# A change to a kernel

A Trainium2 kernel in Tile. Each change is traced through the code before it is run; then its result is given, and at the end why.

## The inputs

From the reference program:

~~~python
D_MODEL = 1024
BATCH = 1
SEQ = 1024
DEPTH = 2
CTX_LEN = 256
GRID_W = 64
HEAD_DIM = 64
NA_HEADS = 6
NA_WIN_ROWS = 8
NA_WIN_COLS = 16
GLA_HEADS = 4
GLA_DK = 32
GLA_DV = 64
GLA_RANK = 16
GLA_GATE_NORM = 16.0
GLA_CHUNK = 64
GQA_Q_HEADS = 6
GQA_KV_HEADS = 2
GQA_REP = GQA_Q_HEADS // GQA_KV_HEADS
Q_BLOCK = 128
ROPE_THETA = 10000.0
ROPE_AXIS_PAIRS = HEAD_DIM // 4
FFN_HIDDEN = ((8 * D_MODEL + 3 * 256 - 1) // (3 * 256)) * 256
NA_W = NA_HEADS * HEAD_DIM
GLA_KW = GLA_HEADS * GLA_DK
GLA_VW = GLA_HEADS * GLA_DV
GQA_QW = GQA_Q_HEADS * HEAD_DIM
GQA_KVW = GQA_KV_HEADS * HEAD_DIM
MIX_W = NA_W + GLA_VW + GQA_QW
IN_WIDTHS = (NA_W, NA_W, NA_W, GLA_KW, GLA_KW, GLA_VW, GLA_VW, 2 * GLA_RANK, GQA_QW, GQA_KVW, GQA_KVW)
IN_COLS = sum(IN_WIDTHS)
IN_SPLITS = [int(s) for s in np.cumsum(IN_WIDTHS)[:-1]]
DEEPNORM_ALPHA = (2.0 * DEPTH) ** 0.25
DEEPNORM_BETA = (8.0 * DEPTH) ** -0.25
LN_EPS = 1e-5
RMS_EPS = 1e-6
kernel_name = 'hybrid_na_gla_gqa_dit_block'
def setup_inputs(seed: int = 0) -> dict:
    key = jax.random.key(seed)
    ks = jax.random.split(key, 20)
    def nrm(k, shape, scale):
        return jax.random.normal(k, shape, jnp.float32) * scale
    L = DEPTH
    return {
        'x': nrm(ks[0], (BATCH, SEQ, D_MODEL), 1.0),
        'c': nrm(ks[1], (BATCH, D_MODEL), 1.0),
        'ctx': nrm(ks[2], (BATCH, CTX_LEN, D_MODEL), 1.0),
        'c_ctx': nrm(ks[3], (D_MODEL,), 1.0),
        'w_ada': nrm(ks[4], (L, D_MODEL, 6 * D_MODEL), 0.5 * D_MODEL ** -0.5),
        'b_ada': nrm(ks[5], (L, 6 * D_MODEL), 0.02),
        'w_in': nrm(ks[6], (L, D_MODEL, IN_COLS), D_MODEL ** -0.5),
        'na_rpb': nrm(ks[7], (L, NA_HEADS, 2 * NA_WIN_ROWS - 1, 2 * NA_WIN_COLS - 1), 0.1),
        'gla_wa2': nrm(ks[8], (L, 2, GLA_RANK, GLA_KW), GLA_RANK ** -0.5),
        'gla_ba': nrm(ks[9], (L, 2, GLA_KW), 0.02),
        'gla_norm_w': 1.0 + nrm(ks[10], (L, GLA_DV), 0.05),
        'gqa_qnorm_w': 1.0 + nrm(ks[11], (L, HEAD_DIM), 0.05),
        'gqa_knorm_w': 1.0 + nrm(ks[12], (L, HEAD_DIM), 0.05),
        'w_out': nrm(ks[13], (L, MIX_W, D_MODEL), DEEPNORM_BETA * MIX_W ** -0.5),
        'ln1_g': 1.0 + nrm(ks[14], (L, D_MODEL), 0.05),
        'ln1_b': nrm(ks[15], (L, D_MODEL), 0.02),
        'w_ffn_in': nrm(ks[16], (L, D_MODEL, 2 * FFN_HIDDEN), D_MODEL ** -0.5),
        'w_ffn_out': nrm(ks[17], (L, FFN_HIDDEN, D_MODEL), DEEPNORM_BETA * FFN_HIDDEN ** -0.5),
        'ln2_g': 1.0 + nrm(ks[18], (L, D_MODEL), 0.05),
        'ln2_b': nrm(ks[19], (L, D_MODEL), 0.02),
    }
def setup_inputs(seed=0):
    import zlib
    import numpy as np
    out = dict(_drawn_inputs(seed))
    spreads = {}
    factors = {'ctx': 6.248,
     'c_ctx': 3.201,
     'b_ada': 5.595,
     'na_rpb': 64.0,
     'gla_wa2': 7.341,
     'gla_ba': 35.387,
     'gla_norm_w': 8.0,
     'gqa_qnorm_w': 8.0,
     'gqa_knorm_w': 8.0}
    for name, (base, spread) in spreads.items():
        noise = np.random.default_rng([zlib.crc32(name.encode()), seed]).standard_normal(out[name].shape)
        drawn = base * np.exp(spread * noise) if base else spread * noise
        out[name] = jnp.asarray(drawn.astype(out[name].dtype))
    for name, factor in factors.items():
        out[name] = (out[name] * factor).astype(out[name].dtype)
    return out
~~~

## The kernel

This version passes the check below. Parts that the changes do not touch are left out, as marked.

~~~python
from contextlib import ExitStack
import concourse.bass as bass
import concourse.tile as tile
from concourse import mybir
from concourse._compat import with_exitstack
F32 = mybir.dt.float32
F32R = mybir.dt.float32r
U32 = mybir.dt.uint32
I32 = mybir.dt.int32
AF = mybir.ActivationFunctionType
ALU = mybir.AluOpType
AX = mybir.AxisListType
PSUM = bass.MemoryType.PSUM
NOSYNC = mybir.DependencyInfo(mybir.DependencyClass.NoSync, mybir.DependencyReason.DATA)
DRAM = bass.MemoryType.DRAM
P = 128
NL = 2
D = 1024
KT = 8
SEQ = 1024
CTX = 256
NT = SEQ + CTX
FF = 2816
NFF = FF // P
ALPHA = (2.0 * NL) ** 0.25
LN_EPS = 1e-5
RMS_EPS = 1e-6
NEG = -3.0e38
FULL = ((0, 512), (512, 512), (1024, 256))
LAT = ((0, 512), (512, 512))
# ... lines 31 to 37 stand in the diff
def body(ctx: ExitStack, tc, xT, cT, w_ada, w_in, nbias, wa2, w_out, w_fi, w_fo, vecs, cc, consts, ropes, gmask, out):
    nc = tc.nc
    act, dve, pool, pe = nc.scalar, nc.vector, nc.gpsimd, nc.tensor
    const = ctx.enter_context(tc.tile_pool(name="const", bufs=1))
    slots = ctx.enter_context(tc.tile_pool(name="slots", bufs=NSLOT))
    wp = ctx.enter_context(tc.tile_pool(name="wp", bufs=2))
    tmp = ctx.enter_context(tc.tile_pool(name="tmp", bufs=4))
    small = ctx.enter_context(tc.tile_pool(name="small", bufs=4))
    mod_p = ctx.enter_context(tc.tile_pool(name="modp", bufs=1))
# ... lines 47 to 50 left out
    spool = ctx.enter_context(tc.tile_pool(name="spool", bufs=3))
    apool = ctx.enter_context(tc.tile_pool(name="apool", bufs=2))
    dram = ctx.enter_context(tc.tile_pool(name="dram", bufs=1, space=DRAM))
    def slot(dt=F32, name="sl"):
        return slots.tile([P, NT], dt, tag="s", name=name)
    def t512(name="t5"):
        return tmp.tile([P, 512], F32, tag="t5", name=name)
# ... lines 58 to 61 left out
    def bank_x(name):
        return ps_x.tile([P, 512], F32, tag="x", name=name)
    def bank_a(name):
        return ps_a.tile([P, 512], F32, tag="a", name=name)
    def f(ap):
        return ap.bitcast(F32)
    cst = const.tile([P, NC_], F32, name="cst")
    nc.sync.dma_start(cst, consts)
    ident = cst[:, C_ID:C_ID + P]
# ... lines 71 to 76 left out
    ones = const.tile([P, P], F32, name="ones")
# ... lines 78 to 102 left out
        sb = t512("adasb")
# ... lines 104 to 107 left out
        c0 = V_BADA + part * KT + half * 4
# ... lines 109 to 114 left out
        ps = bank_p("adaps")
# ... lines 116 to 125 left out
    def ada_tick(n):
        for (l, part, half, k, raw) in ada_run:
# ... lines 128 to 133 left out
        for _ in range(n):
            if ada_todo:
                l, part, half, k = ada_todo.pop(0)
                col = part * D + half * 512
                raw = apool.tile([P, 512], F32, tag="ada", name="adaw")
                nc.sync.dma_start(raw, w_ada[l, k * P:(k + 1) * P, col:col + 512])
                ada_run.append((l, part, half, k, raw))
    def ada_flush():
        while ada_todo or ada_run:
            ada_tick(2)
# ... lines 144 to 148 left out
    def modvec(l, which, gcol=None, bcol=None, gl=None):
        A = mod_p.tile([P, KT, 2], F32, name=f"mA{l}{which}")
        B = mod_p.tile([P, KT, 2], F32, name=f"mB{l}{which}")
# ... lines 152 to 166 left out
    def modulate(uh, ul, src, kt, l, which, t0, n, lo_eng):
        A, B = mvec[l, which]
# ... lines 169 to 171 left out
        act.copy(uh[kt][:, t0:t0 + n], u[:, :n])
        lo_eng.tensor_tensor(out=ul[kt][:, t0:t0 + n], in0=u[:, :n], in1=f(uh[kt][:, t0:t0 + n]), op=ALU.subtract)
    def wunit(src, nk, cols):
        raw = wp.tile([P, 1024], F32, tag="raw", name="wraw", bufs=2)
        hi = wp.tile([P, 1024], F32R, tag="whi", name="whi")
        lo = wp.tile([P, 1024], F32R, tag="wlo", name="wlo")
        n = nk * cols
        r3 = raw[:, :n].rearrange("p (k c) -> p k c", k=nk)
        nc.sync.dma_start(r3, src.rearrange("(k p) c -> p k c", p=P))
# ... lines 181 to 186 stand in the diff
        if permuted and t0 < SEQ:
            def pick(t):
                return t[:, 0:SEQ].rearrange("p (r g c) -> p g r c", g=8, r=16)[:, t0 // P:(t0 + n) // P]
            o = o.rearrange("p (g r c) -> p g r c", r=16, c=8)
        else:
            def pick(t):
                return t[:, t0:t0 + n]
        for k in range(nk):
            a, b = wh[:, k, c0:c0 + cn], wl[:, k, c0:c0 + cn]
            r, q = pick(xh[k]), pick(xl[k])
            pe.matmul(o, lhsT=a, rhs=r, start=(k == 0), stop=False)
            pe.matmul(o, lhsT=a, rhs=q, start=False, stop=False)
            pe.matmul(o, lhsT=b, rhs=r, start=False, stop=(k == nk - 1))
# ... lines 200 to 205 stand in the diff
                pace["n"] += 1
                if pace["n"] % pace["every"] == 0:
                    ada_tick(pace["steps"])
                ps = (bank_p, bank_q)[pace["n"] % 2]("mmps")
                mm3(ps, wh, wl, xh, xl, t0, n, c0, cn, permuted)
                evac(ps, t0, n, c0 // P)
    def rsqrt_cols(src, n, eps):
# ... lines 213 to 218 left out
        for _ in range(3):
            dve.tensor_tensor(out=t, in0=y, in1=y, op=ALU.mult)
            dve.scalar_tensor_tensor(out=t, in0=t, scalar=-0.5, in1=v, op0=ALU.mult, op1=ALU.mult)
            dve.scalar_tensor_tensor(out=y, in0=t, scalar=1.5, in1=y, op0=ALU.add, op1=ALU.mult)
        return y
    def fsum(src, n):
        ps = bank_x("fs")
        for kt in range(KT):
            q = kt % 4
            pe.matmul(ps[32 * q:32 * q + 32, :n], lhsT=ones[:, 0:32], rhs=src(kt), start=(kt < 4), stop=(kt >= 4))
        sb = t512("fssb")
        act.copy(sb[:, :n], ps[:, :n])
        return sb
    NPOOL = 3
    def layer_norm(z, t0, n, consume):
        sl = slice(t0, t0 + n)
        nb = n // P
        sb = fsum(lambda kt: z[kt][:, sl], n)
        mps = bank_x("mean")
        pe.matmul(mps[:, :n], lhsT=onesm, rhs=sb[:, :n], start=True, stop=True)
        msb = t512("meansb")
        act.copy(msb[:, :n], mps[:, :n])
        for kt in range(KT):
            if kt >= KT - NPOOL:
                pool.tensor_tensor(out=z[kt][:, sl], in0=z[kt][:, sl], in1=msb[:, :n], op=ALU.subtract)
            else:
                dve.tensor_tensor(out=z[kt][:, sl], in0=z[kt][:, sl], in1=mps[:, :n], op=ALU.subtract)
        def sq(kt):
            q = t512("lnsq")
            act.activation(q[:, :n], z[kt][:, sl], AF.Square)
            return q[:, :n]
        sb = fsum(sq, n)
        vps = bank_x("var")
        for b in range(nb):
            pe.matmul(vps[:, b:b + 1], lhsT=sb[:, b * P:(b + 1) * P], rhs=onesm[:, 0:1], start=True, stop=True)
        y = rsqrt_cols(vps[:, :nb], nb, LN_EPS)
        rps = bank_x("rstd")
        for b in range(nb):
            pe.matmul(rps[:, b * P:(b + 1) * P], lhsT=y[:, b:b + 1].to_broadcast([P, P]), rhs=ident,
                      start=True, stop=True)
        rsb = t512("rstdsb")
        act.copy(rsb[:, :n], rps[:, :n])
        for kt in range(KT):
            if kt >= KT - NPOOL:
                pool.tensor_tensor(out=z[kt][:, sl], in0=z[kt][:, sl], in1=rsb[:, :n], op=ALU.mult)
            else:
                dve.tensor_tensor(out=z[kt][:, sl], in0=z[kt][:, sl], in1=rps[:, :n], op=ALU.mult)
            consume(kt, sl)
    def rms_cols(src, tcs):
        ps = bank_x("msq")
        nb = 0
        for (t0, n) in tcs:
            sq = t512("sq")
            act.activation(sq[:, :n], src[:, t0:t0 + n], AF.Square)
            for b in range(n // P):
                pe.matmul(ps[:, 2 * nb:2 * nb + 2], lhsT=sq[:, b * P:(b + 1) * P], rhs=blk1[:, 0:P:64],
                          start=True, stop=True)
                nb += 1
        return rsqrt_cols(ps[:, :2 * nb], 2 * nb, RMS_EPS)
    def rms_rows(y, b0, n):
        ps = bank_x("rmsr")
        for b in range(n // P):
            for e in range(2):
                c = 2 * (b0 + b) + e
                pe.matmul(ps[64 * e:64 * e + 64, b * P:(b + 1) * P], lhsT=y[:, c:c + 1].to_broadcast([P, 64]),
                          rhs=ident, start=True, stop=True)
        return ps
    def gate(ins, after):
        if after is not None:
            tc.add_manual_dep(ins.ins, after.ins.name, NOSYNC, reason="buffers in order of use")
        return ins
    def max_rows(mx, nb, Q2):
# ... lines 291 to 294 left out
        ps = bank_x("nmT")
        pe.transpose(ps[:2 * nb, :P], nm[:, :2 * nb], ident)
        sb = small.tile([P, P], F32, tag="nmsb", name="nmsb", bufs=2)
        act.copy(sb[:2 * nb, :], ps[:2 * nb, :P])
        for i in range(2):
            nc.sync.dma_start(f(Q2[64 + i:65 + i, 0:nb * P]), sb[i * nb:(i + 1) * nb, :])
    def scoresT(ps, n, Kd, K2, k0, Qs, Q2, q0):
# ... lines 302 to 331 stand in the diff
    one_sb = slot(F32R, "one_sb")
# ... lines 333 to 338 stand in the diff
            ada_now(0, part, half)
    modvec(0, 0)
    uh = [slot(F32R, f"uh{k}") for k in range(KT)]
    ul = [slot(F32R, f"ul{k}") for k in range(KT)]
    for kt in range(KT):
        xk = slot(F32, "xk")
        nc.sync.dma_start(xk[:, 0:SEQ], xT[kt * P:(kt + 1) * P, :])
        nc.sync.dma_start(xk[:, SEQ:NT], cT[kt * P:(kt + 1) * P, :])
        for (t0, n) in FULL:
            modulate(uh, ul, xk[:, t0:t0 + n], kt, 0, 0, t0, n, dve)
    for l in range(NL):
        last = l == NL - 1
        V = vec[l]
        TOK = LAT if last else FULL
        CT = ((1024, 256),)
        def win(c0, n):
            return w_in[l, :, c0:c0 + n]
        def evac_copy(dst, scale=1.0):
            def ev(ps, t0, n, _):
                if scale == 1.0:
                    act.copy(dst[:, t0:t0 + n], ps[:, :n])
                else:
                    act.activation(dst[:, t0:t0 + n], ps[:, :n], AF.Copy, scale=scale)
            return ev
# ... lines 363 to 371 stand in the diff
        wa = t512("wa")
        dve.memset(wa[0:32, 0:2 * P], 0.0)
        for e in range(2):
            nc.sync.dma_start(wa[16 * e:16 * e + 16, e * P:(e + 1) * P], wa2[l, e])
        for e in range(2):
            a = slot(F32, f"dec{e}")
            for (t0, n) in FULL:
# ... lines 379 to 395 left out
        A = [slots.tile([P, 10, 2, 64], F32, tag="s", name=f"A{i}") for i in range(2)]
# ... lines 397 to 402 left out
        def a_mm(p, ga, gb, xk_):
            ps = bank_a("aps")
            rows = slice(64 * p, 64 * p + 64)
# ... lines 406 to 414 left out
        for i, t0, n in xt:
# ... lines 416 to 446 left out
        def put(i, t0, n, src, scale=1.0):
            hi = spool.tile([P, 512], F32R, tag="hl", name="sphi")
            lo = spool.tile([P, 512], F32R, tag="hl", name="splo")
# ... lines 450 to 471 left out
        def vg(g):
            return Vg[g // 5][:, g % 5]
        NCH = 20
        tot = [small.tile([P, NCH], F32, tag=f"gtot{p}", name="gtot", bufs=1) for p in range(2)]
        FH = [slot(F32, f"FH{p}") for p in range(2)]
        for e, (src, t_) in enumerate(((Fd, 63), (Hd, 0))):
# ... lines 478 to 484 left out
        for e, src in enumerate((Gd, Jd)):
            kd = slot(F32, "kdt")
            for g0, g1 in ((0, 4), (4, 8), (8, 10)):
                pt = bank_a("kdp")
# ... lines 489 to 493 left out
        S = []
        for p in range(2):
# ... lines 496 to 499 left out
            for par in range(2):
                for g0, g1 in ((0, 8), (8, 10)):
                    pt = bank_a("inc")
                    for g in range(g0, g1):
                        for e in range(2):
                            for hh in range(2):
                                h, r0 = 2 * p + hh, 64 * e + 32 * hh
# ... lines 507 to 509 left out
                    for e in range(2):
# ... lines 511 to 516 left out
                        for a0, a1 in runs:
                            b0 = 0 if (e == 0 and par == 1 and a0 == 9) else a0 + d
                            for hh in range(2):
                                r0 = 64 * e + 32 * hh
                                act.copy(St[1 - par][r0:r0 + 32, b0:b0 + a1 - a0, hh * 64:hh * 64 + 64],
                                         pt[r0:r0 + 32, (a0 - g0) * 64:(a1 - g0) * 64].rearrange("p (g c) -> p g c", c=64))
            for i in range(1, NCH - 1):
                for e in range(2):
                    c, nx = order[e][i], order[e][i + 1]
                    d_ = slice(64 * e, 64 * e + 64)
                    cur = St[nx % 2][d_, nx // 2, :]
                    dve.scalar_tensor_tensor(out=cur, in0=St[c % 2][d_, c // 2, :], scalar=tot[p][d_, c:c + 1], in1=cur,
                                             op0=ALU.mult, op1=ALU.add)
        gg = [slot(F32, f"gg{i}") for i in range(2)]
# ... lines 531 to 565 stand in the diff
        nc.sync.dma_start(sinT, ropes[1])
        def norm_rope(i, wcol):
            def ev(ps, t0, n, _):
                src, sq = t512("gsrc"), t512("gsq")
                act.activation(src[:, :n], ps[:, :n], AF.Copy, scale=wcol)
# ... lines 571 to 576 left out
                if t0 < SEQ:
                    sl = slice(t0, t0 + n)
# ... lines 579 to 582 left out
                    pool.tensor_tensor(out=src[:, :n], in0=src[:, :n], in1=cosT[:, sl], op=ALU.mult)
                    dve.tensor_tensor(out=src[:, :n], in0=src[:, :n], in1=r2[:, :n], op=ALU.add)
                rr = rms_rows(y, 0, n)
                dve.tensor_tensor(out=src[:, :n], in0=src[:, :n], in1=rr[:, :n], op=ALU.mult)
                put(i, t0, n, src[:, :n])
            return ev
# ... lines 589 to 608 stand in the diff
            return last_b.get(h - AHEAD, first_a.get(h - 1))
        def load_k(i, e, after):
            Kd, K2 = slot(F32R, "Kd"), slot(F32R, "K2")
            for a in range(2):
                gate(nc.sync.dma_start(f(Kd[64 * a:64 * a + 64, :]), sp[l][i][0][64 * e:64 * e + 64, :]), after)
            gate(nc.sync.dma_start(f(K2[0:64, :]), sp[l][i][1][64 * e:64 * e + 64, :]), after)
            nc.sync.dma_start(f(K2[64:66, :]), onerow)
            return Kd, K2
        def load_q(i, e, after):
            Qs, Q2 = slot(F32R, "Qs"), slot(F32R, "Q2")
            for a in range(2):
# ... lines 620 to 636 stand in the diff
                q2 = Qs[:, j * P:(j + 1) * P]
                sc_ = bank_p("sctx")
                ins = pe.matmul(sc_[:, :256], lhsT=q2, rhs=Kd[:, SEQ:NT], start=True, stop=True)
                first_a.setdefault(h, ins)
                if j >= 8:
                    dve.tensor_reduce(out=mx[:, j:j + 1], in_=sc_[:, :256], axis=AX.X, op=ALU.max)
                    yield
                    continue
                dve.tensor_reduce(out=mc[:, j:j + 1], in_=sc_[:, :256], axis=AX.X, op=ALU.max)
                g0, g1 = max(0, j - 1), min(7, j + 1) + 1
                n = (g1 - g0) * P
                sl_ = bank_p("slat")
                pe.matmul(sl_[:, :n], lhsT=q2, rhs=Kd[:, g0 * P:g1 * P], start=True, stop=True)
                b0 = 384 if j == 0 else (640 if j == 7 else 0)
                dve.tensor_tensor_reduce(out=sl_[:, :n], in0=sl_[:, :n], in1=B[:, b0:b0 + n], scale=1.0,
# ... lines 652 to 658 stand in the diff
            return (o[:, 0:SEQ].rearrange("p (r g c) -> p g r c", g=8, c=8)[:, q0 // P:(q0 + n) // P],
                    lambda t: t.rearrange("p (g r c) -> p g r c", r=16, c=8))
# ... lines 661 to 673 stand in the diff
                    first_b.setdefault(h, ins)
                    act.activation(pt[:, i], ps, AF.Exp)
                for i, (q0, n) in enumerate(QUADS):
                    pe.matmul(av[64 * i:64 * i + 64, :], lhsT=V(kb), rhs=pt[:, i], start=(kb == 8), stop=False)
                pts.append(pt)
# ... lines 679 to 682 left out
            for g in order:
# ... lines 684 to 687 left out
                pt = tmp.tile([P, 512], F32, tag="t5", name="ptl")
# ... lines 689 to 698 left out
                for d0, c0, w in segs:
                    dve.tensor_tensor(out=pt[:, d0 * P:(d0 + w) * P], in0=ps[:, d0 * P:(d0 + w) * P],
                                      in1=BT[:, c0:c0 + w * P], op=ALU.add)
                act.activation(pt[:, :n], pt[:, :n], AF.Exp)
                pool.tensor_tensor(out=acc[:, j0 * P:j1 * P], in0=acc[:, j0 * P:j1 * P], in1=pt[:, :n], op=ALU.add)
                for i in range(2):
                    a0, a1 = max(j0, 4 * i), min(j1, 4 * i + 4)
                    if a0 < a1:
# ... lines 707 to 727 stand in the diff
                gkv[kv] = load_k(S_GK, kv, after)
# ... lines 729 to 735 stand in the diff
            for j in range(NBQ):
                for i, (c0, n) in enumerate(FULL):
                    if j >= 8 and c0 < SEQ:
                        continue
                    ps = bank_p("gs")
                    ins = pe.matmul(ps[:, :n], lhsT=Qs[:, j * P:(j + 1) * P], rhs=Kd[:, c0:c0 + n],
                                    start=True, stop=True)
                    first_a.setdefault(6 + h, ins)
                    dve.tensor_reduce(out=m3[:, j, i:i + 1], in_=ps[:, :n], axis=AX.X, op=ALU.max)
                yield
# ... lines 746 to 763 stand in the diff
                    last_b[6 + h] = ins
                    act.activation(pt[:, i], ps, AF.Exp)
                for i, (q0, n) in enumerate(QUADS):
                    pe.matmul(av[64 * i:64 * i + 64, :], lhsT=Vk(kb), rhs=pt[:, i], start=(kb == 0), stop=(kb == 9))
                if kb:
                    for i, eng in enumerate((pool, dve)):
                        eng.tensor_tensor(out=acc[:, i], in0=(prev if kb == 1 else acc)[:, i], in1=pt[:, i],
# ... lines 771 to 791 stand in the diff
        modvec(l, 1, V_L1G, V_L1B, l)
        aGB = mod_p.tile([P, 2, KT], F32, name=f"aGB{l}")
        dve.tensor_scalar(aGB, V[:, V_L1G:V_L1G + 2 * KT].rearrange("p (a k) -> p a k", a=2), ALPHA, None, ALU.mult)
        z = []
        for kt in range(KT):
            zk = slot(F32, f"z{kt}")
# ... lines 798 to 805 left out
        for o in o_na + o_gl + o_ga:
            a, b = slot(F32R, "oh"), slot(F32R, "ol")
            split(a[:, :NQ], b[:, :NQ], o[:, :NQ])
            oh_all.append(a)
            ol_all.append(b)
        def ev_res(gate, m):
            def ev(ps, t0, n, c):
                s = 0 if t0 < SEQ else 1
                zz = z[m + c][:, t0:t0 + n]
# ... lines 815 to 821 stand in the diff
                dense(w_out[l, :, m * P:(m + 1) * P], oh_all, ol_all, grp, ev_res(2, m))
            for (t0, n) in grp:
                def consume(kt, sl, t0=t0, n=n):
                    modulate(u2h, u2l, z[kt][:, sl], kt, l, 1, t0, n, dve)
# ... lines 826 to 859 stand in the diff
                        modulate(uh, ul, z[kt][:, sl], kt, l + 1, 0, t0, n, dve)
                    (dve if last else pool).tensor_scalar(
                        z[kt][:, sl], z[kt][:, sl], V[:, V_L2G + kt:V_L2G + kt + 1],
                        V[:, V_L2B + kt:V_L2B + kt + 1], ALU.mult, ALU.add)
                    if last:
                        nc.sync.dma_start(out[kt * P:(kt + 1) * P, sl], z[kt][:, sl])
                    elif t0 < SEQ:
                        nc.sync.dma_start(xs[kt * P:(kt + 1) * P, sl], z[kt][:, sl])
                layer_norm(z, t0, n, consume2)
def constants():
    import numpy as np
    cst = np.zeros((P, NC_), np.float32)
    cst[:, C_ID:C_ID + P] = np.eye(P, dtype=np.float32)
    rot = np.zeros((P, P), np.float32)
    for h in range(2):
# ... lines 875 to 900 left out
def bias_index():
    import numpy as np
    r, rr = np.arange(16)[:, None, None, None], np.arange(16)[None, None, :, None]
# ... lines 904 to 915 left out
def kernel(x, c, ctx, c_ctx, w_ada, b_ada, w_in, na_rpb, gla_wa2, gla_ba, gla_norm_w, gqa_qnorm_w, gqa_knorm_w,
# ... lines 917 to 932 left out
    nbias = np.concatenate([tab, pad], axis=2)[:, :, bias_index()]
# ... lines 934 to 941 left out
    for name, a in ins.items():
        a = np.ascontiguousarray(a)
        arrays[f"in_{name}_dram"] = a
        args.append(nc.dram_tensor(f"in_{name}_dram", a.shape, _mybir.dt.from_np(a.dtype), kind="ExternalInput").ap())
    args.append(nc.dram_tensor("out_0_dram", (D, SEQ), F32, kind="ExternalOutput").ap())
# ... lines 947 to 950 left out
~~~

## The check

Each version is built for the chip and then run in the instruction-level simulator with its race detector on. The run must end, and the outputs must be finite and agree with the reference within bounds. A version can fail by a data race, a semaphore race, a deadlock, NaN or inf, wrong values, a read of memory that it has not written, or a refusal by the build. The simulator fills memory that was never written with NaN and refuses most reads of bytes that still belong to an earlier tile. Tile gives a tile its slot at its first write; tiles of one tag take their slots in the order in which the code first writes them, while other ready work may be reordered; a deadlock over slots is found when the kernel is built. The race detector takes semaphore waits and drains, with what follows from them, as order. Queue order serves between TensorE's matmuls and transposes, except in the row-tile case below; on another engine it does not order a compute instruction's write after an earlier compute instruction's read, whatever the distance. It also counts as data races, when nothing orders them, two engines on one PSUM bank and 32-partition quadrant, reads included; two matmuls from different row tiles of one tiling mode into one bank and quadrant; and two Pool instructions in which different Q7 cores both read or both write the same 16 partitions, the cores being counted from each operand's start partition. A wait on an engine's compute instruction covers its earlier compute instructions. Most reads of SBUF or PSUM bytes last written under another tensor's name are refused, padding included.

## Change 1, to the kernel above

~~~diff
--- before.py
+++ after.py
@@ -31,7 +31,9 @@
 HCH = (2, 2, 3, 3, 3, 3, 3, 3)
 NSLOT = 31
 LEAD = 2
+GROUPS = ((LAT[0:1], LAT[1:2], ((1024, 256),)), (LAT[0:1], ((512, 256),), ((768, 256),)))
 AHEAD = 3
+LOADAT = 3
 V_BADA, V_L1G, V_L1B, V_L2G, V_L2B, V_BA, V_GN, V_QN, V_KN, NV = 0, 48, 56, 64, 72, 80, 82, 83, 84, 85
 C_ID, C_ROT, C_BLK, C_DIAG, C_HEAD, NC_ = 0, 128, 256, 384, 448, 450
 @with_exitstack
@@ -181,6 +183,8 @@
         act.copy(hi[:, :n], raw[:, :n])
         pool.tensor_tensor(out=lo[:, :n], in0=raw[:, :n], in1=f(hi[:, :n]), op=ALU.subtract)
         return (hi[:, :n].rearrange("p (k c) -> p k c", k=nk), lo[:, :n].rearrange("p (k c) -> p k c", k=nk))
+    def w4(tag, name):
+        return wp.tile([P, 1024], F32, tag=tag, name=name)
     def mm3(ps, wh, wl, xh, xl, t0, n, c0, cn, permuted=False):
         nk = len(xh)
         o = ps[:cn, :n]
@@ -200,6 +204,13 @@
     pace = {"n": 0, "every": 1, "steps": 2}
     def dense(src, xh, xl, tcs, evac, cols=P, permuted=False):
         wh, wl = wunit(src, len(xh), cols)
+        products(wh, wl, xh, xl, tcs, evac, cols, permuted)
+    def dense_by_group(units, xh, xl, groups):
+        ws = [wunit(src, len(xh), cols) for src, _, cols in units]
+        for tcs in groups:
+            for (wh, wl), (_, evac, cols) in zip(ws, units):
+                products(wh, wl, xh, xl, tcs, evac, cols, False)
+    def products(wh, wl, xh, xl, tcs, evac, cols, permuted):
         for c0 in range(0, cols, P):
             cn = min(P, cols - c0)
             for (t0, n) in tcs:
@@ -302,30 +313,38 @@
         i = pe.matmul(ps[:, :n], lhsT=Kd[:, k0:k0 + P], rhs=Qs[:, q0:q0 + n], start=True, stop=False)
         pe.matmul(ps[:, :n], lhsT=K2[0:66, k0:k0 + P], rhs=Q2[0:66, q0:q0 + n], start=False, stop=True)
         return i
-    def finish(av, acc, quads, dst, h, view):
+    def take(av, fin, c0, n):
+        act.copy(fin[:, c0:c0 + n], av[:, :n])
+    def finish(l, h, fin, acc, cacc, dst, view):
         nat = 64 * (h % 2)
-        nb = sum(n for _, n in quads) // P
+        w = 256 if cacc is None else 320
         ps = bank_x("sums")
-        for b in range(nb):
-            pe.matmul(ps[:, b:b + 1], lhsT=acc[:, b * P:(b + 1) * P], rhs=ones[:, 0:1], start=True, stop=True)
-        ri = small.tile([P, 8], F32, tag="ri", name="ri", bufs=2)
-        dve.reciprocal(ri[:, :nb], ps[:, :nb])
-        rb = bank_x("rb")
-        asb = t512("asb")
-        b = 0
-        for i, (q0, n) in enumerate(quads):
-            rows = slice(64 * i, 64 * i + 64)
-            for k in range(n // P):
-                pe.matmul(rb[rows, k * P:(k + 1) * P], lhsT=ri[:, b:b + 1].to_broadcast([P, 64]), rhs=ident,
+        for q in range(4):
+            pe.matmul(ps[32 * q:32 * q + 32, 0:256], lhsT=ones[:, 0:32], rhs=acc[:, 256 * q:256 * q + 256],
+                      start=True, stop=True)
+        if cacc is not None:
+            for q in range(4):
+                pe.matmul(ps[32 * q:32 * q + 32, 256:320], lhsT=ones[:, 0:32], rhs=cacc[:, 64 * q:64 * q + 64],
                           start=True, stop=True)
-                b += 1
-        m = 64 * len(quads)
-        n = quads[0][1]
-        act.copy(asb[:m, :n], av[:m, :n])
-        for i, (q0, n) in enumerate(quads):
-            rows = slice(64 * i, 64 * i + 64)
-            o, src = view(dst[nat:nat + 64, :], q0, n)
-            dve.tensor_tensor(out=o, in0=src(asb[rows, :n]), in1=src(rb[rows, :n]), op=ALU.mult)
+        sb = t512("sumsb")
+        act.copy(sb[:, :w], ps[:, :w])
+        ri = small.tile([P, 20], F32, tag="ri", name="ri", bufs=2)
+        rd = rinv[l][h]
+        parts = [(0, 512, 16, 0, 0)] + ([] if cacc is None else [(1024, 128, 4, 256, 16)])
+        for c0, n, k, s0, r0 in parts:
+            nc.sync.dma_start(ri[0:64, r0:r0 + k], sb[0:P:32, s0:s0 + 16 * k])
+        nr = w // 16
+        dve.reciprocal(ri[0:64, :nr], ri[0:64, :nr])
+        for c0, n, k, s0, r0 in parts:
+            nc.sync.dma_start(rd[:, c0:c0 + 2 * n], ri[0:64, r0:r0 + k])
+            for i in range(2):
+                nc.sync.dma_start(fin[64 * i:64 * i + 64, c0 + n:c0 + 2 * n],
+                                  rd[:, c0 + n * i:c0 + n * i + n].to_broadcast([64, n]))
+            for i in range(2):
+                rows = slice(64 * i, 64 * i + 64)
+                o, src = view(dst[nat:nat + 64, :], c0 + n * i, n)
+                pool.tensor_tensor(out=o, in0=src(fin[rows, c0:c0 + n]), in1=src(fin[rows, c0 + n:c0 + 2 * n]),
+                                   op=ALU.mult)
     QUADS = ((0, 512), (512, 512))
     xs = dram.tile([D, NT], F32, name="xs")
     onerow = dram.tile([2, NT], F32, name="onerow")
@@ -333,6 +352,7 @@
     act.activation(one_sb[0:2, :], one1[0:2, :].to_broadcast([2, NT]), AF.Copy)
     nc.sync.dma_start(onerow, f(one_sb[0:2, :]))
     S_NK, S_NQ, S_GQ, S_GK = 0, 3, 6, 9
+    rinv = [[dram.tile([1, NT], F32, name=f"ri{l}_{i}") for i in range(12)] for l in range(NL)]
     sp = [[dram.tile([2, P, NT], F32, name=f"sp{l}_{i}") for i in range(10)] for l in range(NL)]
     for half in range(2):
         for part in (1, 0):
@@ -363,9 +383,9 @@
         lrT = slot(F32, "lrT")
         def ev_lr(ps, t0, n, _):
             act.copy(lrT[0:32, t0:t0 + n], ps[0:32, :n])
-        dense(win(1920, 32), uh, ul, FULL, ev_lr, cols=32)
         gk = slot(F32, "gk")
-        dense(win(1280, P), uh, ul, FULL, evac_copy(gk))
+        dense_by_group(((win(1920, 32), ev_lr, 32), (win(1280, P), evac_copy(gk), P)), uh, ul,
+                       GROUPS[0] if l else (FULL,))
         gq = slot(F32, "gq")
         dense(win(1152, P), uh, ul, TOK, evac_copy(gq, 32.0 ** -0.5))
         dec = []
@@ -531,35 +551,6 @@
         for i in range(2):
             dense(win(1664 + i * P, P), uh, ul, TOK,
                   lambda ps, t0, n, _, i=i: act.activation(gg[i][:, t0:t0 + n], ps[:, :n], AF.Silu))
-        o_gl = []
-        tokg = [(0, 8, 0, 512)] + ([] if last else [(8, 2, 1024, 128)])
-        for pr in range(2):
-            O = slot(F32, "gO")
-            o_gl.append(O)
-            for (g0, ng, t0, _) in tokg:
-                for par in range(2):
-                    ps = bank_a("ops")
-                    first = True
-                    for g in range(g0, g0 + ng):
-                        c = 2 * g + par
-                        pe.matmul(ps[:, (g - g0) * 64:(g - g0 + 1) * 64], lhsT=S[pr][par][:, g, :],
-                                  rhs=FH[pr][:, c * 64:c * 64 + 64], start=first, stop=False)
-                        first = False
-                    for g in range(g0, g0 + ng):
-                        for hh in range(2):
-                            h = 2 * pr + hh
-                            pe.matmul(ps[64 * hh:64 * hh + 64, (g - g0) * 64:(g - g0 + 1) * 64],
-                                      lhsT=vg(g)[64 * par:64 * par + 64, h * 64:(h + 1) * 64],
-                                      rhs=A[pr][64 * par:64 * par + 64, g, hh, :], start=False,
-                                      stop=(g == g0 + ng - 1))
-                    act.copy(O[:, g0 * P:(g0 + ng) * P].rearrange("p (g c t) -> p g c t", c=2, t=64)[:, :, par, :],
-                             ps[:, :ng * 64].rearrange("p (g t) -> p g t", t=64))
-            for (t0, n) in TOK:
-                sl = slice(t0, t0 + n)
-                rr = rms_rows(rms_cols(O, ((t0, n),)), 0, n)
-                dve.scalar_tensor_tensor(out=O[:, sl], in0=O[:, sl], scalar=V[:, V_GN:V_GN + 1], in1=rr[:, :n],
-                                         op0=ALU.mult, op1=ALU.mult)
-                pool.tensor_tensor(out=O[:, sl], in0=O[:, sl], in1=gg[pr][:, sl], op=ALU.mult)
         cosT = slots.tile([P, SEQ], F32, tag="s", name="cosT")
         sinT = slots.tile([P, SEQ], F32, tag="s", name="sinT")
         nc.sync.dma_start(cosT, ropes[0])
@@ -589,20 +580,39 @@
         dense(win(2336, P), uh, ul, FULL, norm_rope(S_GK, kn8[l][:, 0:1]))
         for i in range(3):
             dense(win(1952 + i * P, P), uh, ul, TOK, norm_rope(S_GQ + i, V[:, V_QN:V_QN + 1]))
-        Vt = []
-        for i in range(4):
-            vf = slot(F32, "vraw")
-            dense(win(768 + i * P if i < 3 else 2464, P), uh, ul, FULL, evac_copy(vf), permuted=(i < 3))
-            v_ = slot(F32, f"Vt{i}")
-            for g0, g1 in ((0, 4), (4, 8), (8, 10)):
-                pt = bank_x("nvt")
-                for g in range(g0, g1):
-                    pe.transpose(pt[:, (g - g0) * P:(g - g0 + 1) * P], vf[:, g * P:(g + 1) * P], ident)
-                act.copy(v_[:, g0 * P:g1 * P], pt[:, :(g1 - g0) * P])
-            Vt.append(v_)
-        ada_flush()
+        o_gl = []
+        tokg = [(0, 8, 0, 512)] + ([] if last else [(8, 2, 1024, 128)])
+        for pr in range(2):
+            O = slot(F32, "gO")
+            o_gl.append(O)
+            for (g0, ng, t0, _) in tokg:
+                for par in range(2):
+                    ps = bank_a("ops")
+                    first = True
+                    for g in range(g0, g0 + ng):
+                        c = 2 * g + par
+                        pe.matmul(ps[:, (g - g0) * 64:(g - g0 + 1) * 64], lhsT=S[pr][par][:, g, :],
+                                  rhs=FH[pr][:, c * 64:c * 64 + 64], start=first, stop=False)
+                        first = False
+                    for g in range(g0, g0 + ng):
+                        for hh in range(2):
+                            h = 2 * pr + hh
+                            pe.matmul(ps[64 * hh:64 * hh + 64, (g - g0) * 64:(g - g0 + 1) * 64],
+                                      lhsT=vg(g)[64 * par:64 * par + 64, h * 64:(h + 1) * 64],
+                                      rhs=A[pr][64 * par:64 * par + 64, g, hh, :], start=False,
+                                      stop=(g == g0 + ng - 1))
+                    act.copy(O[:, g0 * P:(g0 + ng) * P].rearrange("p (g c t) -> p g c t", c=2, t=64)[:, :, par, :],
+                             ps[:, :ng * 64].rearrange("p (g t) -> p g t", t=64))
+        def gla_norm(pr):
+            O = o_gl[pr]
+            for (t0, n) in TOK:
+                sl = slice(t0, t0 + n)
+                rr = rms_rows(rms_cols(O, ((t0, n),)), 0, n)
+                dve.scalar_tensor_tensor(out=O[:, sl], in0=O[:, sl], scalar=V[:, V_GN:V_GN + 1], in1=rr[:, :n],
+                                         op0=ALU.mult, op1=ALU.mult)
+                pool.tensor_tensor(out=O[:, sl], in0=O[:, sl], in1=gg[pr][:, sl], op=ALU.mult)
         NBQ = NQ // P
-        o_na, o_ga = [], []
+        o_na, o_ga, Vt = [], [], {}
         first_a, first_b, last_b = {}, {}, {}
         heads = {}
         def opens(h):
@@ -620,17 +630,20 @@
                 gate(nc.sync.dma_start(f(Qs[64 * a:64 * a + 64, :NQ]), sp[l][i][a][64 * e:64 * e + 64, :NQ]), after)
             gate(nc.sync.dma_start(f(Q2[0:64, :NQ]), sp[l][i][0][64 * e:64 * e + 64, :NQ]), after)
             return Qs, Q2
-        def na_a(h):
+        def na_load(h):
             pr, e = divmod(h, 2)
             after = opens(h)
             if e == 0:
                 o_na.append(slot(F32, "no"))
             Kd, K2 = load_k(S_NK + pr, e, after)
             Qs, Q2 = load_q(S_NQ + pr, e, after)
-            B = slots.tile([P, 896], F32, tag="s", name="B")
+            B = w4("raw", "B")
             BT = slots.tile([P, 896], F32, tag="s", name="BT")
-            gate(nc.sync.dma_start(B, nbias[l, h, 0]), after)
+            gate(nc.sync.dma_start(B[:, 0:896], nbias[l, h, 0]), after)
             gate(nc.sync.dma_start(BT, nbias[l, h, 1]), after)
+            heads[h] = (Kd, K2, Qs, Q2, BT, B)
+        def na_a(h):
+            Kd, K2, Qs, Q2, BT, B = heads[h]
             mx = small.tile([P, 10], F32, tag="mx", name="mx", bufs=2)
             mc = small.tile([P, 8], F32, tag="mc", name="mc", bufs=2)
             for j in range(NBQ):
@@ -652,7 +665,6 @@
                                          scalar=mc[:, j:j + 1], op0=ALU.add, op1=ALU.max, accum_out=mx[:, j:j + 1])
                 yield
             max_rows(mx[:, :NBQ], NBQ, Q2)
-            heads[h] = (Kd, K2, Qs, Q2, BT)
         def na_view(o, q0, n):
             if q0 >= SEQ:
                 return o[:, q0:q0 + n], lambda t: t
@@ -661,13 +673,13 @@
         def na_b(h):
             pr, e = divmod(h, 2)
             o = o_na[pr]
-            Kd, K2, Qs, Q2, BT = heads.pop(h)
+            Kd, K2, Qs, Q2, BT, _ = heads.pop(h)
             av = bank_a("nav")
-            acc = slots.tile([P, SEQ], F32, tag="s", name="acc")
+            acc = w4("wlo", "acc")
             V = lambda kb: Vt[pr][:, kb * P + 64 * e:kb * P + 64 * e + 64]
             pts = []
             for kb in (8, 9):
-                pt = slots.tile([P, 2, 512], F32, tag="s", name="ptc")
+                pt = w4("whi", "ptc").rearrange("p (a b) -> p a b", a=2)
                 for i, (q0, n) in enumerate(QUADS):
                     ps = bank_q("sT")
                     ins = scoresT(ps, n, Kd, K2, kb * P, Qs, Q2, q0)
@@ -707,21 +719,25 @@
                         pe.matmul(av[64 * i:64 * i + 64, (a0 - 4 * i) * P:(a1 - 4 * i) * P], lhsT=V(g),
                                   rhs=pt[:, (a0 - j0) * P:(a1 - j0) * P], start=False, stop=(g == (4 if i == 0 else 4)))
                 yield
-            finish(av, acc, QUADS, o, h, na_view)
-            if not last:
-                ctx_q(h, o, Kd, K2, Qs, Q2, V)
-        def ctx_q(h, o, Kd, K2, Qs, Q2, V):
+            fin = slot(F32, "fin")
+            take(av, fin, 0, 512)
+            cacc = None if last else ctx_q(fin, Kd, K2, Qs, Q2, V)
+            finish(l, h, fin, acc, cacc, o, na_view)
+        def ctx_q(fin, Kd, K2, Qs, Q2, V):
             av = bank_a("cav")
             pt = slots.tile([P, 3, 256], F32, tag="s", name="ptq")
             for i, kb in enumerate((8, 9)):
                 ps = bank_q("sTc")
                 scoresT(ps, 256, Kd, K2, kb * P, Qs, Q2, SEQ)
                 act.activation(pt[:, i], ps[:, :256], AF.Exp)
-                pe.matmul(av[0:64, :256], lhsT=V(kb), rhs=pt[:, i], start=(i == 0), stop=(i == 1))
+                for e in range(2):
+                    pe.matmul(av[64 * e:64 * e + 64, :P], lhsT=V(kb), rhs=pt[:, i, e * P:e * P + P],
+                              start=(i == 0), stop=(i == 1))
             pool.tensor_tensor(out=pt[:, 2], in0=pt[:, 0], in1=pt[:, 1], op=ALU.add)
-            finish(av, pt[:, 2], ((SEQ, 256),), o, h, lambda o_, q0, n: (o_[:, q0:q0 + n], lambda t: t))
+            take(av, fin, SEQ, P)
+            return pt[:, 2]
         gkv = {}
-        def ga_a(h):
+        def ga_load(h):
             kv = h // 3
             after = opens(6 + h)
             if h % 3 == 0:
@@ -729,7 +745,10 @@
             Kd, K2 = gkv[kv]
             if h % 2 == 0:
                 o_ga.append(slot(F32, "ao"))
-            Qs, Q2 = load_q(S_GQ + h // 2, h % 2, after)
+            heads[6 + h] = load_q(S_GQ + h // 2, h % 2, after)
+        def ga_a(h):
+            Qs, Q2 = heads[6 + h]
+            Kd, _ = gkv[h // 3]
             m3 = small.tile([P, 10, 3], F32, tag="m3", name="m3", bufs=2)
             if not last:
                 dve.memset(m3, NEG)
@@ -746,18 +765,17 @@
             mx = small.tile([P, 10], F32, tag="mx", name="gmx", bufs=2)
             dve.tensor_reduce(out=mx[:, :NBQ], in_=m3[:, :NBQ], axis=AX.X, op=ALU.max)
             max_rows(mx[:, :NBQ], NBQ, Q2)
-            heads[6 + h] = (Qs, Q2)
         def ga_b(h):
             kv = h // 3
             o = o_ga[h // 2]
             Kd, K2 = gkv[kv]
             Qs, Q2 = heads.pop(6 + h)
             av = bank_a("gav")
-            acc = slots.tile([P, 2, 512], F32, tag="s", name="gacc")
+            acc = w4("wlo", "gacc").rearrange("p (a b) -> p a b", a=2)
             Vk = lambda kb: Vt[3][:, kb * P + 64 * kv:kb * P + 64 * kv + 64]
             prev = None
             for kb in range(10):
-                pt = slots.tile([P, 2, 512], F32, tag="s", name="gpt")
+                pt = w4("whi", "gpt").rearrange("p (a b) -> p a b", a=2)
                 for i, (q0, n) in enumerate(QUADS):
                     ps = bank_q("gsT")
                     ins = scoresT(ps, n, Kd, K2, kb * P, Qs, Q2, q0)
@@ -771,21 +789,51 @@
                                           op=ALU.add)
                 prev = pt
                 yield
-            finish(av, acc.rearrange("p a b -> p (a b)"), QUADS, o, h,
+            fin = slot(F32, "fin")
+            take(av, fin, 0, 512)
+            cacc = None if last else ctx_q(fin, Kd, K2, Qs, Q2, Vk)
+            finish(l, 6 + h, fin, acc.rearrange("p a b -> p (a b)"), cacc, o,
                    lambda o_, q0, n: (o_[:, q0:q0 + n], lambda t: t))
-            if not last:
-                ctx_q(h, o, Kd, K2, Qs, Q2, Vk)
+        def load(i):
+            if i < 12:
+                (na_load if i < 6 else ga_load)(i if i < 6 else i - 6)
         def stage_a(i):
             return na_a(i) if i < 6 else ga_a(i - 6)
         def stage_b(i):
             return na_b(i) if i < 6 else ga_b(i - 6)
-        for i in range(LEAD):
-            for _ in stage_a(i):
+        def v_unit(i):
+            vf = slot(F32, "vraw")
+            dense(win(768 + i * P if i < 3 else 2464, P), uh, ul, FULL, evac_copy(vf), permuted=(i < 3))
+            v_ = slot(F32, f"Vt{i}")
+            for g0, g1 in ((0, 4), (4, 8), (8, 10)):
+                pt = bank_x("nvt")
+                for g in range(g0, g1):
+                    pe.transpose(pt[:, (g - g0) * P:(g - g0 + 1) * P], vf[:, g * P:(g + 1) * P], ident)
+                act.copy(v_[:, g0 * P:g1 * P], pt[:, :(g1 - g0) * P])
+            Vt[i] = v_
+        def run(g):
+            for _ in g:
                 pass
+        v_unit(0)
+        gla_norm(0)
+        load(0)
+        run(stage_a(0))
+        v_unit(1)
+        gla_norm(1)
+        v_unit(2)
+        load(1)
+        run(stage_a(1))
+        load(2)
+        v_unit(3)
+        ada_flush()
         for i in range(12):
             live = [stage_b(i)] + ([stage_a(i + LEAD)] if i + LEAD < 12 else [])
+            n = 0
             while live:
                 live = [g for g in live if next(g, 0) is None]
+                n += 1
+                if n == LOADAT:
+                    load(i + LEAD + 1)
         if not last:
             ada_later(l + 1, (1, 0, 2, 4, 3, 5))
             pace.update(every=2, steps=1)
@@ -815,7 +863,7 @@
                 dve.scalar_tensor_tensor(out=zz, in0=ps[:, :n], scalar=mod[l][:, gate, m + c, s:s + 1], in1=zz,
                                          op0=ALU.mult, op1=ALU.add)
             return ev
-        groups = ((LAT[0],), (LAT[1],)) if last else (((1024, 256), LAT[0]), (LAT[1],))
+        groups = GROUPS[l]
         u2h, u2l = oh_all, ol_all
         for grp in groups:
             for m in range(KT):
@@ -826,34 +874,38 @@
                     pool.tensor_scalar(z[kt][:, sl], z[kt][:, sl], aGB[:, 0, kt:kt + 1], aGB[:, 1, kt:kt + 1],
                                        ALU.mult, ALU.add)
                 layer_norm(z, t0, n, consume)
+        def hidden(i, tcs, sg, a_, b_):
+            def ev_g(ps, t0, n, _):
+                act.activation(sg[:, t0:t0 + n], ps[:, :n], AF.Silu)
+            def ev_h(ps, t0, n, _):
+                sl = slice(t0, t0 + n)
+                dve.tensor_tensor(out=sg[:, sl], in0=ps[:, :n], in1=sg[:, sl], op=ALU.mult)
+                act.copy(a_[:, sl], sg[:, sl])
+                dve.tensor_tensor(out=b_[:, sl], in0=sg[:, sl], in1=f(a_[:, sl]), op=ALU.subtract)
+            dense_by_group(((w_fi[l, :, i * P:(i + 1) * P], ev_g, P),
+                            (w_fi[l, :, FF + i * P:FF + (i + 1) * P], ev_h, P)), u2h, u2l, tcs)
+        def hidden_out(i0, nh, hh, hl, tcs):
+            for m in range(0, KT, 2):
+                dense(w_fo[l, i0 * P:(i0 + nh) * P, m * P:(m + 2) * P], hh, hl, tcs, ev_res(5, m), cols=256)
         i0 = 0
         for nh in HCH:
-            hh, hl = [], []
-            for i in range(i0, i0 + nh):
-                sg = slot(F32, "sg")
-                dense(w_fi[l, :, i * P:(i + 1) * P], u2h, u2l, TOK,
-                      lambda ps, t0, n, _, sg=sg: act.activation(sg[:, t0:t0 + n], ps[:, :n], AF.Silu))
-                a_, b_ = slot(F32R, "hh"), slot(F32R, "hl")
-                def ev_h(ps, t0, n, _, sg=sg, a_=a_, b_=b_):
-                    sl = slice(t0, t0 + n)
-                    dve.tensor_tensor(out=sg[:, sl], in0=ps[:, :n], in1=sg[:, sl], op=ALU.mult)
-                    act.copy(a_[:, sl], sg[:, sl])
-                    dve.tensor_tensor(out=b_[:, sl], in0=sg[:, sl], in1=f(a_[:, sl]), op=ALU.subtract)
-                dense(w_fi[l, :, FF + i * P:FF + (i + 1) * P], u2h, u2l, TOK, ev_h)
-                hh.append(a_)
-                hl.append(b_)
+            hs = [(slot(F32, "sg"), slot(F32R, "hh"), slot(F32R, "hl")) for _ in range(nh)]
+            hh, hl = [h_[1] for h_ in hs], [h_[2] for h_ in hs]
+            if i0 + nh < NFF:
+                for i in range(nh):
+                    hidden(i0 + i, groups if i0 + i == 0 else (TOK,), *hs[i])
+                hidden_out(i0, nh, hh, hl, TOK)
             i0 += nh
-            if i0 < NFF:
-                for m in range(0, KT, 2):
-                    dense(w_fo[l, (i0 - nh) * P:i0 * P, m * P:(m + 2) * P], hh, hl, TOK, ev_res(5, m), cols=256)
+        i0 -= nh
         if not last:
             ada_flush()
             modvec(l + 1, 0, V_L2G, V_L2B, l)
             uh = [slot(F32R, f"uh{k}") for k in range(KT)]
             ul = [slot(F32R, f"ul{k}") for k in range(KT)]
         for grp in groups:
-            for m in range(0, KT, 2):
-                dense(w_fo[l, (i0 - nh) * P:i0 * P, m * P:(m + 2) * P], hh, hl, grp, ev_res(5, m), cols=256)
+            for i in range(nh):
+                hidden(i0 + i, (grp,), *hs[i])
+            hidden_out(i0, nh, hh, hl, grp)
             for (t0, n) in grp:
                 def consume2(kt, sl, t0=t0, n=n):
                     if not last:
~~~

### Trace

1. Hunks in order.
- Constants: `GROUPS`, `LOADAT = 3`.
- `w4`: F32 [P,1024] tiles on the `wp` tags `raw`, `whi`, `wlo`.
- `dense` splits into `products`; `dense_by_group` holds several weight units at once.
- `take`/`finish`: sums land in four quadrants of one `x` bank, then go through `ri` [P,20], DRAM `rinv` and a broadcast into a `fin` slot; the final product moves to `pool`.
- `lrT` and `gk` are computed by group.
- GLA output moves after the ropes; V units interleave with heads; loads split from `na_a`/`ga_a`.
- `B`, `acc`, `ptc`, `gpt`, `gacc` leave the `s` tag for `wp` tags.
- `ctx_q` uses two halves of 64 rows.
- FFN: `hidden`, `hidden_out`; the last chunk runs group by group with its `hs` tiles shared by all groups.

2. Does `finish` compute the right numbers? For q = 0..3 the sums of `acc[:, 256*q:256*q+256]` fill rows 32q.. of columns 0:256. `sb[0:P:32, 0:256]` is 4×256 = 1024 elements, and `ri[0:64, 0:16]` is 64×16 = 1024, in the same linear order. The context part is 4×64 = 256 = 64×4, at columns 16:20, with nr = 320/16 = 20. Then `rd[:, 0:1024]` takes 1024 values, and half i reads `rd[:, 512*i:512*i+512]`, matching rows 64i of `av`. Context: c0 = 1024, n = 128, and `take(av, fin, SEQ, P)` fills 1024:1152 while the reciprocals fill 1152:1280. The slot is 1280 wide. Unequal DMA shapes of equal count already occur in `max_rows`. The values hold.

3. Is an accumulation broken by the second `start=True` in the `sums` bank? It clears written-bits of the quadrant but not data, as the Trainium skill's PSUM page says, and nothing accumulates into those columns later. It closes.

4. `wp` tags, two buffers each. `B`: load(0), two V units, load(1), load(2), then `v_unit(3)` needs a `raw` buffer; B1's last read is in `run(stage_a(1))`, before it, so it frees. In the loop load(i+3) at n = 3 reuses the buffer of a finished stage. `whi`: `ptc` for kb 8 and 9, two buffers; `gpt` with `prev`, two. `wlo`: one `acc` per head. `dense_by_group` takes two of each, for two units. Counts fit.

5. The product now on Pool: `pool.tensor_tensor(out=o, in0=src(fin[rows, ...` with rows 64..127 for i = 1. Cores 0-3 read partitions 64-127 there, while the accumulations on `acc` over 128 partitions have cores 4-7 read them. This head's own adds are ordered through the sums matmul and the DMA chain. The next head's `acc` adds use another buffer, and no printed line makes either wait for the other. The Trainium skill's GPSIMD page says that consecutive Pool instructions are no barrier between cores. Whether a core-pair race is left here, or Tile itself orders the two, is a doubt; it arises only when a build exists to run.

6. `s` slots in the FFN, NSLOT = 31. Live throughout: `z`, 8 tiles; `u2h, u2l = oh_all, ol_all`, filled from 3 + 2 + 3 = 8 outputs, so 16 tiles. That is 24. In a middle chunk, nh = 3: `hs[0]` first writes sg, hh, hl; sg's last access is the subtract in its own `hidden`, so it frees before long. Peak: 24 + 6 + 1 = 31. It fits exactly, with one sg at a time, although three names are created at once, because a slot is given at first write.

7. Last chunk: HCH sums to 22 = NFF, its last entry is 3, and the test `i0 + nh < NFF` is false, so nothing is computed there. The work goes to
`for i in range(nh): hidden(i0 + i, (grp,), *hs[i])`
inside `for grp in groups`. Both layers have three groups. Does sg still free early? `ev_g` writes `sg[:, t0:t0 + n]` again in groups 2 and 3 on the same tile, and a tile's release depends on all its accessors. So each sg of the chunk lives until the last group.

8. First group by hand, once the previous chunk's hh and hl have freed. Start 24. i = 0: sg0, hh0, hl0 → 27. i = 1: → 30. i = 2: sg2 → 31. `act.copy(a_[:, sl], sg[:, sl])` is the first write of hh2, slot 32; hl2 would be 33. Neither exists.

9. Could something free a slot later? `z` is needed by `ev_res` and the norm. `u2h`/`u2l` are read by `hidden` of every group, including the third. sg0 frees only after `hidden(19)` of the third group. So the question is whether that later work can overtake the blocked copy.

10. Next in code is `hidden_out`: `dense(w_fo..., hh, hl, ...)` for m = 0, 2, 4, 6. Each takes a `whi` and a `wlo` unit. The m = 0 products need hh2 at k = 2, so its weights stay held; m = 2 holds the second pair; m = 4 cannot get a `whi`. The second group's `hidden` units are later first writes of that same tag, and first writes of one tag keep code order. So they cannot overtake. Cycle: hh2 waits for a slot; slots wait for the third group's `hidden`; its weights wait for `whi`; `whi` waits for products that read hh2.

11. For layer 0 there is a further load: `uh`/`ul` (16 tiles) are first written in `consume2` of the first group while `u2h`/`u2l` still serve later groups. The earlier arrangement finished all hidden work first, so 8 + 6 + 16 = 30 fitted. This only worsens the shortage met in step 8.

12. Remaining: `GROUPS[1]` covers 0..1023 and `GROUPS[0]` covers all 1280 columns; each is a tuple of tuples as `products` needs. `gla_norm` keeps its GLA inputs alive longer in the `s` tag; part of that section is left out, so no total is formed.

13. Ranking: the slot cycle of steps 8-10 is certain, independent of schedule, and is met when the kernel is built. The Pool core overlap of step 5 is a doubt and would come only at a run. The forecast is a deadlock over the `s` slots in the last FFN chunk of layer 0: 33 tiles live against 31.

Verdict before the run: it deadlocks (chance of passing: 4 in 100).

### Result

The version deadlocked.

~~~text
DeadlockException: Deadlock detected!
Tile whi_14384 (needed by I-14387, InstTensorCopy from kernel.py::183) is waiting for a slot of tag 'whi' (without tag= or offset=, a tile's tag is its name) of pool 'wp' (bufs=2); all of that tag's slots are held by whi_14328, whi_14356.
Tile hh_14105 (needed by I-14325, InstTensorCopy from kernel.py::883) is waiting for a slot of tag 's' of pool 'slots' (bufs=31); all of that tag's slots are held by hh_14099, hh_14102, hl_14100, hl_14103, oh_7299, oh_7303, oh_7307, oh_7311, oh_7315, oh_7319, oh_7323, oh_7327, ol_7300, ol_7304, ol_7308, ol_7312, ol_7316, ol_7320, ol_7324, ol_7328, sg_14098, sg_14101, sg_14104, z0_7267, z1_7271, z2_7275, z3_7279, z4_7283, z5_7287, z6_7291, z7_7295.
Tile wraw_14571 (needed by I-14574, InstDMACopy from kernel.py::182) is waiting for a slot of tag 'raw' of pool 'wp' (bufs=2); all of that tag's slots are held by wraw_14383, wraw_14411.
If the tiles on a line above must be live at the same time, raise bufs= for their tag or give some of them another tag.
  line 999, in kernel: with _tile.TileContext(nc, schedule_with_timeline_sim=True) as tc:
~~~

## Trying a fix

Steps 8-11 found it: tag `s` lists 31 holders, among them all three `sg`, while `hh_14105` waits. Here `sg` can live per `hidden` call, and layer 0's `uh`/`ul` can reuse `u2h`/`u2l` columns already consumed. Step 5's final product moves to `dve`.

~~~diff
--- before.py
+++ after.py
@@ -344,5 +344,5 @@
                 rows = slice(64 * i, 64 * i + 64)
                 o, src = view(dst[nat:nat + 64, :], c0 + n * i, n)
-                pool.tensor_tensor(out=o, in0=src(fin[rows, c0:c0 + n]), in1=src(fin[rows, c0 + n:c0 + 2 * n]),
+                dve.tensor_tensor(out=o, in0=src(fin[rows, c0:c0 + n]), in1=src(fin[rows, c0 + n:c0 + 2 * n]),
                                    op=ALU.mult)
     QUADS = ((0, 512), (512, 512))
@@ -875,5 +875,6 @@
                                        ALU.mult, ALU.add)
                 layer_norm(z, t0, n, consume)
-        def hidden(i, tcs, sg, a_, b_):
+        def hidden(i, tcs, a_, b_):
+            sg = slot(F32, "sg")
             def ev_g(ps, t0, n, _):
                 act.activation(sg[:, t0:t0 + n], ps[:, :n], AF.Silu)
@@ -890,6 +891,6 @@
         i0 = 0
         for nh in HCH:
-            hs = [(slot(F32, "sg"), slot(F32R, "hh"), slot(F32R, "hl")) for _ in range(nh)]
-            hh, hl = [h_[1] for h_ in hs], [h_[2] for h_ in hs]
+            hs = [(slot(F32R, "hh"), slot(F32R, "hl")) for _ in range(nh)]
+            hh, hl = [h_[0] for h_ in hs], [h_[1] for h_ in hs]
             if i0 + nh < NFF:
                 for i in range(nh):
@@ -901,6 +902,5 @@
             ada_flush()
             modvec(l + 1, 0, V_L2G, V_L2B, l)
-            uh = [slot(F32R, f"uh{k}") for k in range(KT)]
-            ul = [slot(F32R, f"ul{k}") for k in range(KT)]
+            uh, ul = u2h, u2l
         for grp in groups:
             for i in range(nh):
~~~

The last chunk peaks at 8 `z`, 16 `u2h`/`u2l`, 6 `hh`/`hl` and one `sg`: 31 of 31. `consume2` overwrites only columns whose group's `hidden` calls come earlier, and later groups read other columns. The count has no spare slot. Layer 1 has not been scheduled, and no race check has run on the attention rewrite, so a hidden second fault is the main risk. Chance of passing: 66 in 100.

The patched version passed the check.

The run confirms that the patched version builds and passes the check; it was not run on a chip. The patch cures the slot fault and keeps the work by group. It gives up the final product on Pool, which returns to `dve`. That move and `uh, ul = u2h, u2l` were not run alone, so the pass does not prove that either was needed. The message bears out steps 8 to 10 only; the `uh`/`ul` shortage of step 11 is not in it and rests on the count.

## Why change 1 failed

The check's rules on slots decide it: a tile gets its slot at its first write, and tiles of one tag are first written in code order. Before the change each `sg` was finished with before the next hidden tile was computed; after it, the last chunk holds all three until its last group. The second shortage follows the same rule: new `uh`/`ul` would be first written while `z` and `u2h`/`u2l` are live, 40 tiles before the six `hh`/`hl` are counted.

On a chip. The build stops while the instructions are being ordered, so no program exists and nothing reaches a chip.

The trace in hindsight. The forecast was right, by the right cause; steps 7 to 10 decided it.

Step 11 is false where it says that the new `uh`/`ul` load "only worsens the shortage met in step 8". By count it is a second shortage, which would remain with no `sg` or `hh` live at all. No run showed it alone; the patched version removes it by reusing the tiles.

Step 5's Pool doubt is not settled by a build failure. The patched version moves that product to `dve`, so its pass does not settle the doubt either. Step 12 rested partly on left-out lines and formed no total.

To carry over. When a loop over token groups is put around work that used to run once per tile, recount the tag's slots with every tile that a later group writes again, or still reads, held until the last group that uses it; then check whether the later work that would free those slots needs first writes, on the same tag or another, that must queue behind a blocked one.
